# A change to a kernel

A Trainium2 kernel in raw Bass. Each change is traced through the code before it is run; then its result is given, and at the end why.

## The inputs

From the reference program:

~~~python
D_MODEL = 2048
BATCH = 1
SEQ = 256
DEPTH = 1
DEC_BATCH = 8
DEC_SEQ = 1
PAST_LEN = 2048
PAGE_SIZE = 128
D_MIX = D_MODEL
D_HGRN = D_MIX // 2
HGRN_DK = 128
HGRN_DV = 128
HGRN_HEADS = D_HGRN // HGRN_DV
D_FORGET = HGRN_HEADS * HGRN_DK
D_POOL = D_MIX - D_HGRN
POOL_WINDOWS = (2, 4, 8, 16)
N_POOL = len(POOL_WINDOWS)
D_PG = D_POOL // N_POOL
POOL_BUF = max(POOL_WINDOWS) - 1
D_IN = 2 * D_FORGET + 2 * D_HGRN + D_POOL
D_FF = -(-(8 * D_MODEL) // (3 * 256)) * 256
PLE_DIM = 256
CHUNK = 16
EPS = 1e-6
kernel_name = "hymba_hgrn2_multiscale_pool_decoder"
_drawn_inputs = setup_inputs
def setup_inputs(seed: int = 0) -> dict:
    key = jax.random.key(seed)
    ks = jax.random.split(key, 20)
    f32 = jnp.float32
    def nrm(k, shape, scale):
        return jax.random.normal(k, shape, f32) * scale
    def gain(k, shape):
        return 1.0 + 0.02 * jax.random.normal(k, shape, f32)
    return {
        'x_prompt': nrm(ks[0], (BATCH, SEQ, D_MODEL), 1.0),
        'x_sample': nrm(ks[1], (DEC_BATCH, DEC_SEQ, D_MODEL), 1.0),
        'state_hgrn': nrm(ks[2], (DEPTH, DEC_BATCH, HGRN_HEADS, HGRN_DK, HGRN_DV), 0.5),
        'state_pool': nrm(ks[3], (DEPTH, DEC_BATCH, POOL_BUF, D_POOL), 1.0),
        'p_prompt': nrm(ks[4], (DEPTH, BATCH, SEQ, PLE_DIM), 1.0),
        'p_sample': nrm(ks[5], (DEPTH, DEC_BATCH, DEC_SEQ, PLE_DIM), 1.0),
        'g_mix': gain(ks[6], (DEPTH, D_MODEL)),
        'w_in': nrm(ks[7], (DEPTH, D_MODEL, D_IN), D_MODEL ** -0.5),
        'lb_logits': nrm(ks[8], (DEPTH, D_FORGET), 0.5),
        'g_head': gain(ks[9], (DEPTH, HGRN_DV)),
        'w_pool': nrm(ks[10], (DEPTH, N_POOL, D_PG, D_PG), D_PG ** -0.5),
        'pool_scale': gain(ks[11], (DEPTH, D_POOL)),
        'w_out': nrm(ks[12], (DEPTH, D_MIX, D_MODEL), D_MIX ** -0.5),
        'g_ffn': gain(ks[13], (DEPTH, D_MODEL)),
        'w_gate_up': nrm(ks[14], (DEPTH, D_MODEL, 2 * D_FF), D_MODEL ** -0.5),
        'w_down': nrm(ks[15], (DEPTH, D_FF, D_MODEL), D_FF ** -0.5),
        'w_ple': nrm(ks[16], (DEPTH, PLE_DIM, D_MODEL), PLE_DIM ** -0.5),
        'g_ple': gain(ks[17], (DEPTH, D_MODEL)),
        'w_ple_gate': nrm(ks[18], (DEPTH, D_MODEL, D_MODEL), D_MODEL ** -0.5),
        'g_final': gain(ks[19], (D_MODEL,)),
    }
def setup_inputs(seed=0):
    import zlib
    import numpy as np
    out = dict(_drawn_inputs(seed))
    spreads = {}
    factors = {'g_head': 7.106, 'pool_scale': 5.444, 'g_ffn': 4.746, 'g_ple': 7.438, 'g_final': 2.91}
    for name, (base, spread) in spreads.items():
        noise = np.random.default_rng([zlib.crc32(name.encode()), seed]).standard_normal(out[name].shape)
        drawn = base * np.exp(spread * noise) if base else spread * noise
        out[name] = __import__('jax').numpy.asarray(drawn.astype(out[name].dtype))
    for name, factor in factors.items():
        out[name] = (out[name] * factor).astype(out[name].dtype)
    return out
~~~

## The kernel

This version passes the check below. Parts that the changes do not touch are left out, as marked.

~~~python
from contextlib import ExitStack
import numpy as np
import concourse.bass as bass
from concourse import mybir
ALU = mybir.AluOpType
ACT = mybir.ActivationFunctionType
F32 = mybir.dt.float32
F16 = mybir.dt.float16
U8 = mybir.dt.uint8
P = 128
D = 2048
KT = D // P
# ... lines 13 to 28 left out
TPG = COLS // P
RAW_SLOTS = 4
HL_SLOTS = 8
AHEAD = 4
WSCALE = 1024.0
NSCALE = 8.0
HSCALE = 0.25
# ... lines 36 to 38 left out
C_H = 1.0 / (WSCALE * HSCALE)
# ... lines 40 to 49 left out
class Stage:
    def __init__(self, prev, groups, bpg, closed=False, vstep=None, after_pad=0, dmas=1,
                 narrow=False, by_block=False, tpg=TPG):
        self.dmas, self.narrow = dmas, narrow
        self.groups, self.bpg, self.closed, self.after_pad = groups, bpg, closed, after_pad
# ... lines 55 to 61 left out
        self.b_end = self.b0 + groups * bpg
        self.v_end = self.v0 + groups * self.vstep
        closings = groups * (bpg if closed else 1)
# ... lines 65 to 67 left out
        self.l_end = [self.l0[s] + groups * self.per[s] * dmas for s in range(RAW_SLOTS)]
# ... lines 69 to 86 left out
    def one_tile(self, i):
        return self.narrow and isinstance(i, int) and i == self.groups - 1
# ... lines 89 to 106 left out
S_DOWN = Stage(S_FFN, D // 256, FT // 4, vstep=FT // 4 + 1, by_block=True, tpg=2)
S_GATE = Stage(S_DOWN, 4, 8, after_pad=1, narrow=True)
NBLOCKS = S_GATE.b_end
# ... lines 110 to 199 left out
def build(nc, io):
    with ExitStack() as ctx:
        def sb(name, shape, dt=F32):
            return ctx.enter_context(nc.sbuf_tensor(name, shape, dt))
        def sem(name):
            return ctx.enter_context(nc.semaphore(name))
# ... lines 206 to 220 left out
        h_all = hid[:, :].rearrange("p (k t) -> p k t", t=TOK)
# ... lines 222 to 246 left out
        y_blk = big[:, 5 * D // 2:5 * D // 2 + 12 * SEQ].rearrange("p (c m k f) -> p c m k f", c=3, m=8, f=32)
        y_rows = nc.dram_tensor("y_rows", (3, 32, 8, COLS), F32, kind="Internal").ap()
        h_smp, y_smp = (big[:, 2 * D + n * P:2 * D + (n + 1) * P] for n in range(2))
        pd_hi = big[:, 0:HEADS * TOK // 2].bitcast(F16).rearrange("p (k t) -> p k t", t=TOK)
        pd_lo = big[:, HEADS * TOK // 2:HEADS * TOK].bitcast(F16).rearrange("p (k t) -> p k t", t=TOK)
        scores = mix[:, 0:1024].rearrange("p (a h t) -> p a h t", a=2, h=4)
        k_end16 = mix[:, 1536:2560].bitcast(F16).rearrange("p (n h a d) -> p n h a d", n=2, h=4, a=2)
        v16 = mix[:, 2560:3584].bitcast(F16).rearrange("p (n h a v) -> p n h a v", n=2, h=4, a=2)
        sc16 = xe[:, 4160:5696].bitcast(F16).rearrange("p (n a h t) -> p n a h t", n=2, a=3, h=4)
        kv_smp = xe[:, 0:512].bitcast(F16).rearrange("p (s h j d) -> p s h j d", s=2, h=2, j=2)
        buf_tok = xe[0:NSAMP * POOL_BUF, 1024:2048]
        WPAD = 16
        win = [xe[:, 2048 + 544 * n:2592 + 544 * n].rearrange("p (h t) -> p h t", h=2) for n in range(2)]
        u_last = xe[0:POOL_BUF + NSAMP, 3136:4160]
        kv_wide = [xe[:, n:n + 1024].bitcast(F16).rearrange("p (s c r) -> p s c r", s=2, r=32) for n in (3136, 1024)]
        sb_sum = sb("sb_sum", [P, 8, NSAMP])
        state = sb("state", [P, 2, NSAMP, P])
        s16 = sb("s16", [P, 2, NSAMP, P], F16)
        t16 = mix[:, :].bitcast(F16).rearrange("p (h f q t) -> p h f q t", h=2, f=4, t=HALF_T)
        s_hi = (s16[:, 0], xe[:, 512:1024].bitcast(F16).rearrange("p (b v) -> p b v", b=NSAMP))
        s_lo = (s16[:, 1], mix[:, 3584:4096].bitcast(F16).rearrange("p (b v) -> p b v", b=NSAMP))
        q16 = sb("q16", [P, HEADS, NSAMP, 2], F16)
        s_final = sb("s_final", [P, 4, P])
        o_tok = sb("o_tok", [P, HEADS, 2, P])
        s_sum = [x.bitcast(F16).rearrange("p (f h q c) -> p f h q c", f=4, h=2, c=P)
                 for x in (state[:].rearrange("p h b v -> p (h b v)"), o_tok[:].rearrange("p h a v -> p (h a v)"))]
        gate_t = sb("gate_t", [P, TPG, TOK])
        a32 = sb("a32", [P, 2, TOK])
        tg32 = sb("tg32", [P, 2, TOK])
        dt16 = [x.bitcast(F16) for x in (mix[:, :], big[:, 2 * FFW:2 * FFW + 4 * TOK], spare[:, 660:660 + 4 * TOK])]
        dt16 += [s16[:].rearrange("p a b v -> p (a b v)")[:, 0:4 * TOK]]
        dt16 += [x.rearrange("p a t -> p (a t)").bitcast(F16) for x in (a32[:], tg32[:], gate_t[:, 0:2])]
        dt16 = [x.rearrange("p (h f q t) -> p h f q t", h=2, f=4, t=HALF_T) for x in dt16]
        ident = sb("ident", [P, P])
        ones = sb("ones", [P, P])
        ident16 = sb("ident16", [P, P], F16)
        masks = sb("masks", [P, MASKS], U8)
        rcnt = sb("rcnt", [P, 4, 16])
        win_sel = sb("win_sel", [NSAMP * POOL_BUF, 4, NSAMP])
        vec = sb("vec", [P, NVEC])
        gm8 = sb("gm8", [P, KT])
        gf8 = sb("gf8", [P, KT])
        gh8 = sb("gh8", [P, 1])
        ps8 = sb("ps8", [P, 8])
        lbt = sb("lbt", [P, 4, 8])
        nomlb = sb("nomlb", [P, 8])
        ss = sb("ss", [P, 3])
        rs = sb("rs", [P, 3])
        rt = sb("rt", [P, HEADS * 2])
        ss_o = sb("ss_o", [P, HEADS, 2])
        rs_o = sb("rs_o", [P, HEADS, 2])
        o_smp = sb("o_smp", [P, HEADS, NSAMP])
        o_sq = sb("o_sq", [P, HEADS, NSAMP])
# ... lines 300 to 306 stand in the diff
        ss10, rs10, nt10 = (gate_t[:, n, 0:2 + NSAMP] for n in range(3))
        sq_act, sq_dve = gate_t[:, 3, 0:2], gate_t[:, 3, 8:10]
        xs_sq = mix[:, 0:KT * NSAMP].rearrange("p (k b) -> p k b", b=NSAMP)
        xs_n = mix[:, KT * NSAMP:2 * KT * NSAMP].rearrange("p (k b) -> p k b", b=NSAMP)
        xs_ssq = mix[:, 2 * KT * NSAMP:2 * KT * NSAMP + NSAMP]
        idle16 = hi[:, HL_SLOTS - 1, 0:TOK]
        acc = ctx.enter_context(nc.psum_tensor("acc", [P, TPG, 512], F32))
        wrk = ctx.enter_context(nc.psum_tensor("wrk", [P, JOB_BANKS, 512], F32))
        es_bank = JOB["es"] % JOB_BANKS
        third = [wrk[:, (es_bank + n) % JOB_BANKS, :] for n in (1, 2)]
        class Sums:
            def __init__(self, half, last=False):
                self.pair = acc[:, 2 * half:2 * half + 2, 0:TOK]
                self.a, self.b, self.c = acc[:, 2 * half, :], acc[:, 2 * half + 1, :], third[half]
                self.p1, self.p5, self.p7 = (self.c[:, n * HALF_T:(n + 1) * HALF_T] for n in range(3))
                self.p2, self.p3, self.p6 = (self.a[:, n * HALF_T:(n + 1) * HALF_T] for n in range(3))
                self.p4 = self.b[:, 0:HALF_T]
                if last:
                    self.p6, self.p7 = self.p7, self.p6
        banks = [Sums(0), Sums(1)]
        last_banks = Sums(1, last=True)
        landed = [sem(f"landed{s}") for s in range(RAW_SLOTS)]
        hi_done, lo_done, used = sem("hi_done"), sem("lo_done"), sem("used")
        acc_done, acc_free = sem("acc_done"), sem("acc_free")
        gate_ready = sem("gate_ready")
        job_done = sem("job_done")
        drained = {"act": sem("drained_act"), "dve": sem("drained_dve")}
        x_in = [sem("x_in0"), sem("x_in1"), sem("x_in_smp")]
        id_in, c_in, v_in, p_in, buf_in = sem("id_in"), sem("c_in"), sem("v_in"), sem("p_in"), sem("buf_in")
        state_in = [sem("state_in0"), sem("state_in1")]
        state_out = [sem("state_out0"), sem("state_out1")]
        stored, buf_stored = sem("stored"), sem("buf_stored")
        const_ready, idle_ready, xq_ready, ns_ready = sem("const_ready"), sem("idle_ready"), sem("xq_ready"), sem("ns_ready")
        xs_ready, ns_hi = sem("xs_ready"), sem("ns_hi")
        x_blk_in, masks_ready, x_ready = sem("x_blk_in"), sem("masks_ready"), sem("x_ready")
        sq_ready, mean_ready, rstd_ready, xn_ready = sem("sq_ready"), sem("mean_ready"), sem("rstd_ready"), sem("xn_ready")
        n_hi_ready, n_ready, n_odd = sem("n_hi_ready"), sem("n_ready"), sem("n_odd")
        q16_ready, s_hi_ready, s_lo_ready = sem("q16_ready"), sem("s_hi_ready"), sem("s_lo_ready")
        lev_ready, tot_ready, zero_ready = sem("lev_ready"), sem("tot_ready"), sem("zero_ready")
        tok_hi, sc_ready = sem("tok_hi"), sem("sc_ready")
        sf_out = sem("sf_out")
        pool_ready, pd_hi_ready, pd_ready = sem("pool_ready"), sem("pd_hi_ready"), sem("pd_ready")
        mix_tmp, mix_hi, mix_ready = sem("mix_tmp"), sem("mix_hi"), sem("mix_ready")
        chain = sem("chain")
        esum_ready, hsq_ready, diag_ready = sem("esum_ready"), sem("hsq_ready"), sem("diag_ready")
        out_chain, ffn_chain, down_chain, gate_chain = (sem(n) for n in ("out_chain", "ffn_chain", "down_chain", "gate_chain"))
# ... lines 353 to 358 stand in the diff
        ff_ready, hg_ready, xn_o = sem("ff_ready"), sem("hg_ready"), sem("xn_o")
        t_ready, sum_ready, p1_ready, up_chain, ff_hi_ready = (
            sem(n) for n in ("t_ready", "sum_ready", "p1_ready", "up_chain", "ff_hi_ready"))
        down_sums, down_p1, h_ready, nh_ready = (sem(n) for n in ("down_sums", "down_p1", "h_ready", "nh_ready"))
        half_done = sem("half_done")
        named = {"used": used, "acc_done": acc_done}
        def ntmp(k):
            return (a32, tg32)[k % 4 // 2][:, k % 2, :]
        def y_bank(eng, name):
            eng.wait_ge(job_done, job_value(name))
            return wrk[:, JOB[name] % JOB_BANKS, :]
        def y_cols(c):
            return slice(Y_GROUPS[c][0] * P, (Y_GROUPS[c][-1] + 1) * P)
        def late_bank(n, cols):
            return n if cols is LATE_COLS else n - LATE_TILES[0]
        def wait_tile(eng, st, i, n, j=0):
            name, value = st.tile_done(i, n, j)
            eng.wait_ge(named[name], value)
        def rows(ap):
            return ap.rearrange("o (k p) n -> p (o k) n", p=P)
        w_in, w_out, w_ple, w_down, w_gate = (rows(io[n]) for n in ("w_in", "w_out", "w_ple", "w_down", "w_ple_gate"))
        w_gu = io["w_gate_up"].rearrange("o (k p) (s n) -> p (o k) s n", p=P, s=2)
        w_pool = io["w_pool"].rearrange("o g (k p) n -> p (o g) k n", p=P)
        def y_turns(queue, c):
            queue.wait_ge(y_turned, 2 * (c + 1))
            for q in range(4):
                dst = y_rows[c].rearrange("r m (k q f) -> q r (m k) f", q=4, f=32)[q]
                src = y_blk[32 * q:32 * q + 32, c].rearrange("r m k f -> r (m k) f")
                queue.dma_start(dst, src).then_inc(y_out[c], 16)
            queue.wait_ge(y_out[c], 16 * 4)
            for a in range(2):
                for m in range(4):
                    queue.dma_start(y_tok[32 * m:32 * m + 32, a, y_cols(c)], y_rows[c, :, 4 * a + m, :]).then_inc(y_in[c], 16)
        block = ctx.enter_context(nc.Block())
        @block.sync
        def _(sp):
            def load(st, i, j, src, first=False):
                if not first:
                    sp.wait_ge(lo_done, st.block(i, j) - st.raw_before(i, j) + 1)
                s = st.raw_slot(j)
                dst = raw[:, s, :]
                if st.dmas == 2:
                    dst = dst.rearrange("p (k s n) -> p k s n", k=BLOCK_KT, s=2)
                    for half in range(2):
                        sp.dma_start(dst[:, :, half, :], src[:, :, half, :]).then_inc(landed[s], 16)
                    return
                if len(src.shape) == 3:
                    dst = dst.rearrange("p (k n) -> p k n", k=src.shape[1])
                elif len(src.shape) == 4:
                    dst = dst.rearrange("p (g k n) -> p g k n", g=src.shape[1], k=src.shape[2])
                sp.dma_start(dst, src).then_inc(landed[s], 16)
            def std(w):
                return lambda i, j: w[:, 2 * j:2 * j + 2, bass.ds(i * COLS, COLS)]
# ... lines 412 to 417 left out
            for i in range(S_IN.groups):
# ... lines 419 to 433 left out
            with sp.Fori(0, S_FFN.groups) as i:
                for j in range(8):
                    load(S_FFN, i, j, gate_up(i, j))
            with sp.Fori(0, S_DOWN.groups) as i:
                for j in range(S_DOWN.bpg):
                    load(S_DOWN, i, j, w_down[:, 4 * j:4 * j + 4, bass.ds(i * 256, 256)])
            for j in range(8):
                load(S_GATE, 0, j, std(w_gate)(0, j))
            with sp.Fori(1, S_GATE.groups - 1) as i:
                for j in range(8):
                    load(S_GATE, i, j, std(w_gate)(i, j))
            for j in range(8):
                load(S_GATE, S_GATE.groups - 1, j, one_tile(w_gate)(S_GATE.groups - 1, j))
# ... lines 447 to 463 left out
        def _(pool):
# ... lines 465 to 484 left out
            def x_blocks(ns):
                for n in ns:
# ... lines 487 to 523 left out
        def _(act):
            def split(st, i, j, half=0):
                act.wait_ge(landed[st.raw_slot(j)], 16 * st.landed(i, j))
                b = st.block(i, j)
                if not (isinstance(b, int) and b < HL_SLOTS):
                    act.wait_ge(used, b - st.hl_before(i, j) + 1)
                nc.scalar.activation(hi[:, st.hl_slot(j, half), :], raw[:, st.raw_slot(j), :], ACT.Copy,
                                     scale=WSCALE).then_inc(hi_done, 1)
            def gates(st, i, ns, c, j=0, reuse=False):
                for n in ns:
                    if reuse:
                        act.wait_ge(acc_free, st.tile(i, n) - (TPG - 1))
                    wait_tile(act, st, i, n, j)
                    if st is S_IN and IN_KIND[i] == "f":
                        head, tail, smp = pieces(gate_t[:, n, :])
                        nc.scalar.activation(head, acc[:, n, 0:P], ACT.Sigmoid, scale=c)
                        nc.scalar.activation(backwards(tail), acc[:, n, P:SEQ], ACT.Sigmoid, scale=c)
                        nc.scalar.activation(smp, acc[:, n, SEQ:TOK], ACT.Sigmoid, scale=c).then_inc(gate_ready, 1)
                        continue
                    nc.scalar.activation(gate_t[:, n, :], acc[:, n, 0:TOK], ACT.Sigmoid, scale=c).then_inc(gate_ready, 1)
            def group(st, i, evac, nxt=None, between=None, done=AHEAD, late=0):
                for j in range(done, st.bpg):
                    split(st, i, j)
                    if between and j == AHEAD + 1:
                        between()
                if nxt is None:
                    for j in range(AHEAD - late):
                        split(st, i + 1, j)
                else:
                    for j in range(min(AHEAD, nxt.bpg)):
                        split(nxt, 0, j)
                evac()
                for j in range(AHEAD - late, AHEAD):
                    split(st, i + 1, j)
# ... lines 558 to 563 left out
            for a in range(2):
# ... lines 565 to 567 left out
                nc.scalar.activation(junk[:, 0:HALF_D], x_tok[:, a, 0:HALF_D], ACT.Square, accum_out=sq_act[:, a:a + 1])\
# ... lines 569 to 593 left out
            def evict_in(i):
                if i in IN_GATED:
                    if i in (3, 6):
                        act.wait_ge(acc_free, TPG * i)
                    gates(S_IN, i, range(TPG), C_N)
# ... lines 599 to 624 left out
            def quad_part(c, r):
# ... lines 626 to 644 left out
                elif r in (20, 21):
# ... lines 646 to 650 left out
                    for h in range(2):
                        for a in range(2):
                            nc.scalar.activation((a32, tg32)[h][:, a, 0:P], o_ps[:, h, a, :], ACT.Square, scale=C_T,
# ... lines 654 to 678 left out
            def mix_high(j):
                act.wait_ge(mix_tmp, j + 1)
                nc.scalar.activation(m_hi[:, 2 * j:2 * j + 2, 0:SEQ], (a32, tg32)[j % 2][:, :, 0:SEQ], ACT.Copy)\
# ... lines 682 to 688 left out
            def square_h(i):
                for n in range(TPG):
                    act.wait_ge(acc_free, S_OUT_P[i].tile(0, n) + 1)
                    act.wait_ge(out_chain, i * TPG + (n + 1))
                    nc.scalar.activation(gate_t[:, n, :], h_all[:, i * TPG + n, :], ACT.Square).then_inc(hsq_ready, 1)
# ... lines 694 to 741 left out
                    act.wait_ge(xn_ready, X_SCALED + k + 1)
                    nc.scalar.activation(n_hi[:, k, :], ntmp(k), ACT.Copy).then_inc(n_hi_ready, 1)
            for j in (6, 7):
                split(S_FFN0, 0, j)
            for j in range(AHEAD - 1):
                split(S_FFN, 0, j)
            gates(S_FFN0, 0, range(2), C_FFN)
            split(S_FFN, 0, AHEAD - 1)
            def ff_high(i):
                act.wait_ge(ffn_chain, i + 1)
                nc.scalar.activation(ff_hi[:, bass.ds(i * 2, 2), :], a32[:], ACT.Copy).then_inc(ff_hi_ready, 1)
            def ffn_group(i, nxt, i_nxt):
                split(S_FFN, i, 4)
                ff_high(i)
                for j in range(5, 8):
                    split(S_FFN, i, j)
                act.wait_ge(used, S_FFN.block(i, 3) + 1)
                for n in range(2):
                    nc.scalar.activation(gate_t[:, n, :], acc[:, n, 0:TOK], ACT.Sigmoid, scale=C_FFN).then_inc(gate_ready, 1)
                for j in range(AHEAD):
                    split(nxt, i_nxt, j)
                act.wait_ge(used, S_FFN.block(i, 7) + 1)
                nc.scalar.activation(comb[:, 0:HALF_T], banks[1].p1, ACT.Copy).then_inc(p1_ready, 1)
            with act.Fori(0, S_FFN.groups - 1) as i:
                ffn_group(i, S_FFN, i + 1)
            ffn_group(S_FFN.groups - 1, S_DOWN, 0)
            def next_high(i):
                act.wait_ge(h_ready, i + 1)
                at = bass.ds(i * 2, 2)
                nc.scalar.activation(n_hi[:, at, :], h_all[:, at, :], ACT.Copy, scale=HSCALE).then_inc(nh_ready, 1)
            def down_group(i, half, nxt, first=False):
                for j in range(4, S_DOWN.bpg):
                    split(S_DOWN, i, j, half)
                    if first and j == 4:
                        ff_high(S_FFN.groups)
                    if first and j == 5:
                        act.wait_ge(mean_ready, 5)
                        nc.scalar.activation(rstd_bc, rstd_bc, ACT.Sqrt).then_inc(rstd_ready, 1)
                    if not first and j == 7:
                        next_high(i - 1)
                for j in range(AHEAD):
                    if nxt is S_DOWN:
                        split(S_DOWN, i + 1, j, 1 - half)
                    else:
                        split(nxt, 0, j)
                if not first:
                    act.wait_ge(used, S_DOWN.block(i, S_DOWN.bpg - 1) + (1 if nxt is S_DOWN else 0))
                    nc.scalar.activation(comb[:, 0:HALF_T], banks[half].p1, ACT.Copy).then_inc(down_p1, 1)
            down_group(0, 0, S_DOWN, first=True)
            down_group(1, 1, S_DOWN)
            with act.Fori(1, S_DOWN.groups // 2 - 1) as i:
                down_group(i * 2, 0, S_DOWN)
                down_group(i * 2 + 1, 1, S_DOWN)
# ... lines 795 to 814 stand in the diff
            nc.scalar.activation(rs[:, 1:3], rs[:, 1:3], ACT.Sqrt).then_inc(rstd_ready, 1)
            late_sigmoid(2, LAST_COLS, 3)
            act.wait_ge(rs_final, 1)
            nc.scalar.activation(y_tok[:, 1, Y_LATE:], y_bank(act, "yp_3_1"), ACT.Copy, scale=rs[:, 1:2])\
                .then_inc(drained["act"], 1)
            nc.scalar.activation(y_smp, y_bank(act, "yq")[:, 0:P], ACT.Copy, scale=rs[:, 2:3]).then_inc(drained["act"], 1)
            late_sigmoid(3, LAST_COLS, 4)
            act.wait_ge(mean_ready, 7)
            nc.scalar.activation(rs[:, 0:1], rs[:, 0:1], ACT.Sqrt).then_inc(rstd_ready, 1)
            act.wait_ge(rs_final, 2)
            nc.scalar.activation(y_tok[:, 0, Y_LATE:], y_bank(act, "yp_3_0"), ACT.Copy, scale=rs[:, 0:1])\
                .then_inc(drained["act"], 1)
            act.wait_ge(drained["act"], drain_of("yp_3_0")[1])
            act.dma_start(io["y_prompt"][0, 0:P, Y_LATE:], y_tok[:, 0, Y_LATE:]).then_inc(stored, 16)
        @block.vector
        def _(dve):
            links = [0]
            stt, ts, tt = nc.vector.scalar_tensor_tensor, nc.vector.tensor_scalar, nc.vector.tensor_tensor
            def link(ins):
                if isinstance(ins, str):
                    dve.wait_ge(drained["dve"], drain_of(ins)[1])
                    return
                links[0] += 1
                ins.then_inc(chain, 1)
                dve.wait_ge(chain, links[0])
            def split(st, i, j, half=0):
                dve.wait_ge(hi_done, st.block(i, j) + 1)
                stt(lo[:, st.hl_slot(j, half), :], raw[:, st.raw_slot(j), :], WSCALE, hi[:, st.hl_slot(j, half), :],
                    ALU.mult, ALU.subtract).then_inc(lo_done, 1)
            def group(st, i, evac, nxt=None, between=None, done=AHEAD, late=0):
                later = [(st, i, j) for j in range(done, st.bpg)]
                later += [(st, i + 1, j) for j in range(AHEAD - late)] if nxt is None else \
                    [(nxt, 0, j) for j in range(min(AHEAD, nxt.bpg))]
                for n, s in enumerate(later):
                    split(*s)
                    if between:
                        between(n)
                evac()
                for j in range(AHEAD - late, AHEAD):
                    split(st, i + 1, j)
            def wait_job(name):
                dve.wait_ge(job_done, job_value(name))
            def newton(r, v, tmp):
                link(stt(tmp, r, -0.5, r, ALU.mult, ALU.mult))
                link(tt(tmp, tmp, v, ALU.mult))
                return stt(r, tmp, 1.5, r, ALU.add, ALU.mult)
            def token_rstd(name, n):
                ts(ss[:, 0:2], bank(name)[:, 0:2], 1.0 / D, EPS, ALU.mult, ALU.add)
                link(drain(ts(ss[0:NSAMP, 2:3], bank(name)[0:NSAMP, 2:3], 1.0 / D, EPS, ALU.mult, ALU.add), name))
                nc.vector.reciprocal(rs[:], ss[:]).then_inc(mean_ready, 1)
                dve.wait_ge(rstd_ready, n)
                return newton(rs[:], ss[:], rt[:, 0:3])
            def rstd_row(name, n):
                link(drain(ts(h_sq, bank(name)[:, 0:TOK], 1.0 / D, EPS, ALU.mult, ALU.add), name))
                nc.vector.reciprocal(rstd_bc, h_sq).then_inc(mean_ready, 1)
                dve.wait_ge(rstd_ready, n)
                return newton(rstd_bc, h_sq, tg32[:, 0, :])
# ... lines 872 to 887 left out
            x_s = h_all[:, :, SEQ:TOK]
# ... lines 889 to 1124 left out
            def mix_part(j):
# ... lines 1126 to 1128 left out
                stt((a32, tg32)[j % 2][:, :, 0:SEQ], bank(f"ot_{j}").rearrange("p (h t) -> p h t", h=2), gh8[:, 0:1],
                    sg_all[:, 2 * j:2 * j + 2, 0:SEQ], ALU.mult, ALU.mult).then_inc(mix_tmp, 1)
            def mix_low(j, done):
                dve.wait_ge(mix_hi, done)
                dve.wait_ge(mix_tmp, j + 1)
                drain(tt(m_lo[:, 2 * j:2 * j + 2, 0:SEQ], (a32, tg32)[j % 2][:, :, 0:SEQ],
# ... lines 1135 to 1146 left out
            def out_tiles(st, i):
                for n in range(TPG):
                    wait_tile(dve, st, 0, n)
                    h = h_all[:, i * TPG + n, :]
                    stt(h, acc[:, n, 0:TOK], C_N, h, ALU.mult, ALU.add).then_inc(acc_free, 1)
            def out_sums(i):
                for n in range(TPG):
                    dve.wait_ge(hsq_ready, i * TPG + (n + 1))
                    dve.wait_ge(out_chain, i * TPG + (TPG + n))
                    tt(h_ssq, h_ssq, gate_t[:, n, :], ALU.add).then_inc(out_chain, 1)
            for b in range(MIX_END):
# ... lines 1158 to 1232 left out
                if b in range(X_TURN_AT, X_TURN_AT + KT // 2):
                    ks = slice(2 * (b - X_TURN_AT), 2 * (b - X_TURN_AT) + 2)
                    dve.wait_ge(x_blk_in, 16 * 4 * (SEQ // 32))
                    nc.vector.transpose(h_all[:, ks, 0:SEQ], x_blk[:, ks, :]).then_inc(x_ready, 1)
                if b == POOL_AT + 2:
                    nc.vector.memset(h_ssq, 0.0).then_inc(out_chain, TPG)
# ... lines 1239 to 1249 left out
            for k in range(KT + 2):
                if k < KT:
# ... lines 1252 to 1257 left out
                    n_part = stt(ntmp(k), h_all[:, k, :], gf8[:, k:k + 1], bank("hb")[:, 0:TOK], ALU.mult, ALU.mult)
# ... lines 1259 to 1265 left out
            def gate_ffn(g):
                dve.wait_ge(gate_ready, g * 2 + (SIG_FFN + 2))
                stt(tg32[:], acc[:, 0:2, 0:TOK], C_FFN, gate_t[:, 0:2, :], ALU.mult, ALU.mult).then_inc(acc_free, 2)
            def evac_ffn0():
                gate_ffn(0)
                dve.wait_ge(acc_free, S_FFN0.tile(0, 2))
                for n in range(2):
                    wait_tile(dve, S_FFN0, 0, 2 + n)
                    last = stt(a32[:, n, :], acc[:, 2 + n, 0:TOK], C_FFN, tg32[:, n, :], ALU.mult, ALU.mult)
# ... lines 1275 to 1287 left out
            def up_ffn(i):
# ... lines 1289 to 1292 left out
                stt(a32[:], comb2, C_FFN, tg32[:], ALU.mult, ALU.mult).then_inc(ffn_chain, 1)
            def ff_low(i):
                dve.wait_ge(ff_hi_ready, i + 1)
                at = bass.ds(i * 2, 2)
                tt(ff_lo[:, at, :], a32[:], ff_hi[:, at, :], ALU.subtract).then_inc(ff_ready, 1)
# ... lines 1298 to 1365 left out
            def ffn_group(i, nxt, i_nxt, between=None):
# ... lines 1367 to 1381 left out
                for j in range(AHEAD):
                    split(nxt, i_nxt, j)
                    if between and j == 1:
                        between()
# ... lines 1386 to 1390 left out
            with dve.Fori(0, KT - 1) as i:
                ffn_group(i, S_FFN, i + 1, lambda: square_e(i + 1))
            with dve.Fori(KT - 1, S_FFN.groups - 1) as i:
                ffn_group(i, S_FFN, i + 1)
            ffn_group(S_FFN.groups - 1, S_DOWN, 0)
# ... lines 1396 to 1400 left out
            def next_low(i):
                dve.wait_ge(nh_ready, i + 1)
                at = bass.ds(i * 2, 2)
                stt(n_lo[:, at, :], h_all[:, at, :], HSCALE, n_hi[:, at, :], ALU.mult, ALU.subtract).then_inc(n_ready, 2)
# ... lines 1405 to 1421 left out
            def down_evac(i, half):
                h = h_all[:, bass.ds(i * 2, 2), :]
# ... lines 1424 to 1427 left out
            def first_evac():
                h = h_all[:, 0:2, :]
# ... lines 1430 to 1433 left out
            def last_evac():
                i = S_DOWN.groups - 1
                h = h_all[:, 2 * i:2 * i + 2, :]
                dve.wait_ge(down_p1, i)
                combine_last(last_banks, (i - 1) * 3)
                nc.vector.memset(h_ssq, 0.0)
                dve.wait_ge(acc_free, S_DOWN.tile(i, 2))
                stt(h, comb2, C_FF, h, ALU.mult, ALU.add).then_inc(h_ready, 1)
            def down_first():
                split(S_DOWN, 0, 4)
                ff_low(S_FFN.groups)
                split(S_DOWN, 0, 5)
                sum_of_e()
                for j in range(6, 10):
                    split(S_DOWN, 0, j)
                for f in range(2):
                    for n in range(len(T_LATE)):
                        token_sums_down(f, T_LATE, n)
                split(S_DOWN, 0, 10)
                split(S_DOWN, 1, 0, 1)
                for f in range(2, 4):
                    for n in range(len(T_LATE)):
                        token_sums_down(f, T_LATE, n)
                split(S_DOWN, 1, 1, 1)
                scale_e(0)
                for j in range(2, AHEAD):
                    split(S_DOWN, 1, j, 1)
            def down_group(i, half, nxt=None, evac=None):
                def sums(u, fs=range(3)):
                    for f in fs:
                        down_sum(i, half, u, f)
                def ahead(j):
                    if nxt:
                        split(nxt, 0, j)
                    else:
                        split(S_DOWN, i + 1, j, 1 - half)
                sums(0)
                split(S_DOWN, i, 4, half)
                if evac:
                    evac()
                else:
                    down_evac(i - 1, 1 - half)
                split(S_DOWN, i, 5, half)
                sums(1)
                for j in range(6, 9):
                    split(S_DOWN, i, j, half)
                sums(2, (0,))
                next_low(i - 1)
                split(S_DOWN, i, 9, half)
                sums(2, (1, 2))
                split(S_DOWN, i, 10, half)
                sums(3)
                ahead(0)
                scale_e(i)
                for j in range(1, AHEAD):
                    ahead(j)
            down_first()
            down_group(1, 1, evac=first_evac)
            with dve.Fori(1, S_DOWN.groups // 2 - 1) as i:
                down_group(i * 2, 0)
                down_group(i * 2 + 1, 1)
# ... lines 1495 to 1522 stand in the diff
                for n in range(2):
                    dve.wait_ge(hg_ready, c * TPG + (2 * n + 2))
                    of = h_all[:, c * TPG + 2 * n:c * TPG + 2 * n + 2, 0:SEQ].rearrange("p k (m f) -> p k m f", f=32)
                    to = y_blk[:, c, :, 2 * n:2 * n + 2, :].rearrange("p m k f -> p k m f")
                    nc.vector.transpose(to, of).then_inc(y_turned, 1)
            group(S_GATE, 0, lambda: (dve.wait_ge(e_ready, KT), evac_gate(0)),
                  between=lambda n: next_low(S_DOWN.groups - 1) if n == 1 else None)
            for i in range(1, S_GATE.groups - 1):
                group(S_GATE, i, lambda: evac_gate(i), between=lambda n: (gained(i - 1), turned(i - 1)) if n == 5 else None)
            last_gate = S_GATE.groups - 1
            def late_tile(n, cols, sig, at, summed):
                dve.wait_ge(tail_sig, sig)
                h, t, sq = tile_of(h_all, last_gate, n)[:, cols], tg32[:, 0, cols], h_sq[:, cols]
                stt(t, gate_t[:, n, cols], one(g_ple, last_gate, n), tile_of(e_all, last_gate, n)[:, cols],
                    ALU.mult, ALU.mult).then_inc(tail_chain, 1)
                dve.wait_ge(tail_chain, at + 1)
                tt(h, h, t, ALU.add).then_inc(tail_chain, 1)
                dve.wait_ge(tail_chain, at + 2)
                tt(sq, h, h, ALU.mult).then_inc(tail_chain, 1)
                if summed:
                    dve.wait_ge(tail_chain, at + 3)
                    tt(h_ssq[:, cols], h_ssq[:, cols], sq, ALU.add).then_inc(tail_chain, 1)
            def late_gain(n, toks):
                h = tile_of(h_all, last_gate, n)[:, toks]
                ts(h, h, one(g_fin, last_gate, n), None, ALU.mult).then_inc(hg_part, 1)
            def late_rstd(name, at, n, cols, value):
                v, r = ss[:, cols], rs[:, cols]
                wait_job(name)
                link(drain(ts(v, bank(name)[:, 0:n], 1.0 / D, EPS, ALU.mult, ALU.add), name))
                nc.vector.reciprocal(r, v).then_inc(mean_ready, 1)
                dve.wait_ge(rstd_ready, at)
                newton(r, v, rt[:, 0:n]).then_inc(rs_final, 1)
                dve.wait_ge(rs_final, value)
            def scaled(a, cols):
                ts(y_tok[:, a, cols], y_tok[:, a, cols], rs[:, a:a + 1], None, ALU.mult).then_inc(y_scaled, 1)
            split(S_GATE, last_gate, 4)
# ... lines 1559 to 1571 stand in the diff
            both = [x[:, SEQ:TOK].unsqueeze(2).to_broadcast([P, NSAMP, KT]) for x in (h_ssq, h_sq)]
            tt(smp_sums.rearrange("p (b k) -> p b k", k=KT), both[0], both[1], ALU.add).then_inc(tail_chain, 1)
            late_gain(2, slice(P, SEQ))
            dve.wait_ge(tail_chain, 6)
            late_gain(3, slice(P, SEQ))
            tt(h_smp.rearrange("p (b k) -> p b k", k=KT), h_all[:, :, SEQ:TOK].rearrange("p k b -> p b k"),
               g_fin.unsqueeze(1).to_broadcast([P, NSAMP, KT]), ALU.mult).then_inc(hg_part, 1)
            late_rstd("ya", 7, 2, slice(1, 3), 1)
            for c in range(len(Y_GROUPS)):
                dve.wait_ge(y_in[c], 16 * 8)
            scaled(1, slice(0, Y_EARLY))
            scaled(1, slice(Y_EARLY, Y_LATE))
            late_tile(2, LAST_COLS, 3, 8, True)
            late_gain(2, LAST_COLS)
            late_tile(3, LAST_COLS, 4, 12, False)
            late_gain(3, LAST_COLS)
            late_rstd("yb", 8, 1, slice(0, 1), 2)
            scaled(0, slice(0, Y_CUT))
            scaled(0, slice(Y_CUT, Y_LATE))
        @block.tensor
        def _(pe):
            mm = nc.tensor.matmul
            def first_block(small):
                for kk in range(BLOCK_KT):
                    pe.wait_ge(drained["dve"], drain_of(f"n1_{kk}")[1])
                    for n in range(TPG):
                        out, cols = acc[:, n, 0:TOK], slice(kk * COLS + n * P, kk * COLS + (n + 1) * P)
                        mm(out, hi[:, 0, cols], n_hi[:, kk, :], start=kk == 0, stop=False)
                        mm(out, hi[:, 0, cols], n_lo[:, kk, :], start=False, stop=False)
                        last = mm(out, lo[:, 0, cols], n_hi[:, kk, :], start=False, stop=False)
                        if kk:
                            next(small, None)
                last.then_inc(used, 1)
                for _ in small:
                    pass
            def stream(st, i, x_hi, x_lo, ready=None, layout=None, sigmoid_frees=False, woven=None, blocks=None):
                for j in range(blocks or st.bpg):
                    pe.wait_ge(lo_done, st.block(i, j) + 1)
                    if ready:
                        ready(j)
                    small = woven(j) if woven else iter(())
                    narrow = st.one_tile(i)
                    if st is S_IN and j == 0 and i == 0:
                        first_block(small)
                        continue
                    for n in (j // 2,) if narrow else range(TPG):
                        if j == 0 or st.closed or (narrow and j % 2 == 0):
                            t = st.tile(i, n, j)
                            if st is S_IN and IN_KIND[i - 1] == "f":
                                pe.wait_ge(gate_ready, TPG * IN_GATED.index(i - 1) + n + 1)
                            elif sigmoid_frees:
                                pe.wait_ge(gate_ready, t - (S_GATE.t0 - SIG_GATE) - (TPG - 1))
# ... lines 1624 to 1895 left out
            for i in range(1, S_IN.groups):
# ... lines 1897 to 1913 left out
            def token_sums(name, summed, value):
                out = job(name)
                pe.wait_ge(summed, value)
                for n in range(3):
                    m = P if n < 2 else NSAMP
                    last = mm(out[0:m, n:n + 1], h_ssq[:, n * P:n * P + m], ones[:, 0:1], start=True, stop=True)
# ... lines 1920 to 1979 left out
            with pe.Fori(0, S_FFN.groups) as i:
# ... lines 1981 to 2022 left out
            with pe.Fori(1, S_DOWN.groups // 2 - 1) as i:
                down_group(i * 2, 0)
                down_group(i * 2 + 1, 1)
            down_group(S_DOWN.groups - 2, 0)
            down_group(S_DOWN.groups - 1, 1, final=True)
            stream(S_GATE, 0, n_hi, n_lo, ready=lambda j: pe.wait_ge(n_ready, KT // 2 + 2 * j + 2))
            with pe.Fori(1, S_GATE.groups - 1) as i:
                stream(S_GATE, i, n_hi, n_lo, sigmoid_frees=True)
            last_gate = S_GATE.groups - 1
            stream(S_GATE, last_gate, n_hi, n_lo, sigmoid_frees=True, blocks=2 * LATE_TILES[0])
            def late_pass(n, cols, small):
                out = acc[:, late_bank(n, cols), cols]
                pe.wait_ge(gate_ready, SIG_GATE + last_gate * TPG + (n + 1 - TPG if cols is LATE_COLS else n - 1))
                for j in (2 * n, 2 * n + 1):
                    pe.wait_ge(lo_done, S_GATE.block(last_gate, j) + 1)
                    for kk in range(8):
                        kt, slot = 8 * (j % 2) + kk, S_GATE.hl_slot(j)
# ... lines 2040 to 2052 left out
            def late_sums():
                out = job("ya")
                pe.wait_ge(tail_chain, 8)
                for src in (h_ssq, h_sq):
                    mm(out[:, 0:1], src[:, P:SEQ], ones[:, 0:1], start=src is h_ssq, stop=src is h_sq)
# ... lines 2058 to 2060 left out
                for n, k in enumerate(range(12, 16)):
                    if k >= 14:
                        pe.wait_ge(hg_part, k - 13)
                    last = nc.tensor.transpose(out[:, n * P:(n + 1) * P], h_all[:, k, P:SEQ], ident[:])
# ... lines 2065 to 2074 left out
            def last_turns(ks):
                for k in ks:
                    last = nc.tensor.transpose(turns[:, (k - 12) * P:(k - 11) * P], h_all[:, k, 0:P], ident[:])
# ... lines 2078 to 2083 left out
            mm(sums[:, 0:1], h_ssq[:, LAST_COLS], ones[:, 0:1], start=True, stop=False)
# ... lines 2085 to 2088 left out
            mm(sums[:, 0:1], h_sq[:, LAST_COLS], ones[:, 0:1], start=False, stop=True).then_inc(job_done, 1)
# ... lines 2090 to 2128 left out
~~~

## The check

Each version is built for the chip and then run in the instruction-level simulator with its race detector on. The run must end, and the outputs must be finite and agree with the reference within bounds. A version can fail by a data race, a semaphore race, a deadlock, NaN or inf, wrong values, a read of memory that it has not written, or a refusal by the build. The simulator fills memory that was never written with NaN and refuses most reads of bytes that still belong to an earlier tile. The race detector takes semaphore waits and drains, with what follows from them, as order. Queue order serves between TensorE's matmuls and transposes, except in the row-tile case below; on another engine it does not order a compute instruction's write after an earlier compute instruction's read, whatever the distance. It also counts as data races, when nothing orders them, two engines on one PSUM bank and 32-partition quadrant, reads included; two matmuls from different row tiles of one tiling mode into one bank and quadrant; and two Pool instructions in which different Q7 cores both read or both write the same 16 partitions, the cores being counted from each operand's start partition. A wait on an engine's compute instruction covers its earlier compute instructions. Most reads of SBUF or PSUM bytes last written under another tensor's name are refused, padding included.

## Change 1, to the kernel above

~~~diff
--- before.py
+++ after.py
@@ -300,7 +300,7 @@
         o_ms = sb("o_ms", [P, HEADS, NSAMP])
         pt_hi = sb("pt_hi", [P, 2, TOK], F16)
         pt_lo = sb("pt_lo", [P, 2, TOK], F16)
-        h_sq, h_ssq = a32[:, 0, :], a32[:, 1, :]
+        h_sq, h_ssq, h_sq1 = a32[:, 0, :], a32[:, 1, :], tg32[:, 1, :]
         k_pack = a32[:].rearrange("p a t -> p (a t)")[:, 0:4 * P].rearrange("p (h t) -> p h t", h=4)
         rstd_bc, smp_sums = gate_t[:, TPG - 1, :], gate_t[:, 0, 0:P]
         diag, diag_smp = tg32[:, 0, 0:SEQ], tg32[0:NSAMP, 1, 0:NSAMP]
@@ -353,6 +353,7 @@
         e_rstd, e_ready, osq_ready, kv4_ready, xn_bc, rs_final = sem("e_rstd"), sem("e_ready"), sem("osq_ready"), sem("kv4_ready"), sem("xn_bc"), sem("rs_final")
         y_scaled = sem("y_scaled")
         y_turned = sem("y_turned")
+        gate_sq, gate_sum_done = sem("gate_sq"), sem("gate_sum_done")
         y_out, y_in = ([sem(f"{n}{c}") for c in range(3)] for n in ("y_out", "y_in"))
         tail_acc, tail_sig, tail_chain, hg_part = sem("tail_acc"), sem("tail_sig"), sem("tail_chain"), sem("hg_part")
         rs0_ready, xn_act, packed = sem("rs0_ready"), sem("xn_act"), sem("packed")
@@ -795,20 +796,27 @@
             down_group(S_DOWN.groups - 2, 0, S_DOWN)
             down_group(S_DOWN.groups - 1, 1, S_GATE)
             act.wait_ge(e_ready, KT)
-            group(S_GATE, 0, lambda: gates(S_GATE, 0, range(TPG), C_H), between=lambda: next_high(S_DOWN.groups - 1))
-            with act.Fori(1, S_GATE.groups - 1) as i:
-                group(S_GATE, i, lambda: gates(S_GATE, i, range(TPG), C_H, reuse=True))
+            def squares(i, ns=range(TPG)):
+                for n in ns:
+                    act.wait_ge(gate_chain, i * TPG + n + 1)
+                    if i or n >= 2:
+                        act.wait_ge(gate_sum_done, i * TPG + n - 1)
+                    nc.scalar.activation((h_sq, h_sq1)[n % 2], h_all[:, i * TPG + n, :], ACT.Square).then_inc(gate_sq, 1)
+            group(S_GATE, 0, lambda: (gates(S_GATE, 0, range(TPG), C_H), squares(0)), between=lambda: next_high(S_DOWN.groups - 1))
+            for i in range(1, S_GATE.groups - 1):
+                group(S_GATE, i, lambda: (gates(S_GATE, i, range(TPG), C_H, reuse=True), squares(i)))
             last = S_GATE.groups - 1
             def late_sigmoid(n, cols, value):
                 act.wait_ge(tail_acc, value)
                 src = acc[:, late_bank(n, cols), cols]
                 nc.scalar.activation(gate_t[:, n, cols], src, ACT.Sigmoid, scale=C_H).then_inc(tail_sig, 1)
-            split(S_GATE, last, 4)
-            split(S_GATE, last, 5)
+            for j in range(4, 7):
+                split(S_GATE, last, j)
             gates(S_GATE, last, (0,), C_H, reuse=True)
-            split(S_GATE, last, 6)
             split(S_GATE, last, 7)
+            squares(last, (0,))
             gates(S_GATE, last, (1,), C_H, reuse=True)
+            squares(last, (1,))
             late_sigmoid(2, LATE_COLS, 1)
             late_sigmoid(3, LATE_COLS, 2)
             act.wait_ge(mean_ready, 6)
@@ -1495,28 +1503,35 @@
             down_group(S_DOWN.groups - 2, 0)
             down_group(S_DOWN.groups - 1, 1, nxt=S_GATE)
             last_evac()
-            def gate_tile(i, n, summed=True):
+            def gate_tile(i, n):
                 dve.wait_ge(gate_ready, i * TPG + (SIG_GATE + n + 1))
+                if i or n:
+                    dve.wait_ge(gate_chain, i * TPG + n)
                 h = tile_of(h_all, i, n)
                 stt(tg32[:, 0, :], gate_t[:, n, :], one(g_ple, i, n), tile_of(e_all, i, n),
                     ALU.mult, ALU.mult).then_inc(acc_free, 1)
                 dve.wait_ge(acc_free, S_GATE.tile(i, n) + 1)
                 tt(h, h, tg32[:, 0, :], ALU.add).then_inc(gate_chain, 1)
-                dve.wait_ge(gate_chain, (i * TPG + n) * 3 + 1)
-                tt(h_sq, h, h, ALU.mult).then_inc(gate_chain, 1)
-                if summed:
-                    dve.wait_ge(gate_chain, (i * TPG + n) * 3 + 2)
-                    tt(h_ssq, h_ssq, h_sq, ALU.add).then_inc(gate_chain, 1)
+            def gate_sum(i, n):
+                dve.wait_ge(gate_sq, i * TPG + n + 1)
+                if i or n:
+                    dve.wait_ge(gate_sum_done, i * TPG + n)
+                tt(h_ssq, h_ssq, (h_sq, h_sq1)[n % 2], ALU.add).then_inc(gate_sum_done, 1)
             def evac_gate(i):
-                for n in range(TPG):
+                gate_tile(i, 0)
+                gate_tile(i, 1)
+                for n in range(2, TPG):
+                    gate_sum(i, n - 2)
                     gate_tile(i, n)
+                gate_sum(i, 2)
+                gate_sum(i, 3)
             at, n = VEC_AT["g_ple"]
             g_ple = vec[:, at:at + n]
             gf = VEC_AT["g_final"][0]
             g_fin = vec[:, gf:gf + KT]
             def gained(i, ns=range(TPG)):
                 for n in ns:
-                    dve.wait_ge(gate_chain, (i * TPG + n) * 3 + 2)
+                    dve.wait_ge(gate_sq, i * TPG + n + 1)
                     h = tile_of(h_all, i, n)[:, 0:SEQ]
                     ts(h, h, one(g_fin, i, n), None, ALU.mult).then_inc(hg_ready, 1)
             def turned(c):
@@ -1559,13 +1574,15 @@
             gained(last_gate - 1)
             split(S_GATE, last_gate, 5)
             turned(last_gate - 1)
+            split(S_GATE, last_gate, 6)
             gate_tile(last_gate, 0)
-            split(S_GATE, last_gate, 6)
             split(S_GATE, last_gate, 7)
+            gate_tile(last_gate, 1)
+            gate_sum(last_gate, 0)
             gained(last_gate, (0,))
-            gate_tile(last_gate, 1)
+            gate_sum(last_gate, 1)
             gained(last_gate, (1,))
-            dve.wait_ge(gate_chain, (last_gate * TPG + 2) * 3)
+            dve.wait_ge(gate_sum_done, last_gate * TPG + 2)
             late_tile(2, LATE_COLS, 1, 0, True)
             late_tile(3, LATE_COLS, 2, 4, False)
             dve.wait_ge(tail_chain, 7)
~~~

### Trace

1. Hunks in diff order.
 - Names: `h_sq1 = tg32[:, 1, :]` joins `h_sq` (`a32[:, 0, :]`) and `h_ssq` (`a32[:, 1, :]`).
 - Semaphores `gate_sq` and `gate_sum_done` are added.
 - ACT: `squares` is added; the middle gate groups leave `act.Fori` for a Python loop; the last group's splits, gates and squares are reordered.
 - DVE: `gate_tile` loses the square and sum, and `gate_chain` now rises by 1 per tile instead of 3. `gate_sum` is added, `evac_gate` interleaves the two, and `gained` waits on `gate_sq`.
 - DVE last group: reordered, with the final wait now `gate_sum_done`.

2. Legality of operands. The new ACT instruction reads `h_all[:, k, :]` and writes `a32[:, 0, :]` or `tg32[:, 1, :]`, all fp32 SBUF of TOK columns. The new sum takes SBUF operands at partition 0 on VectorE. `ACT.Square` is a function the kernel already uses. No tensor is added, so no space sum is due, and the semaphores grow by two.

3. Counts for tile k = 4i + n.
 - `gate_tile` increments `gate_chain` once, to k+1. Square k waits `gate_chain >= k+1` and raises `gate_sq` to k+1.
 - Sum k waits `gate_sq >= k+1` and, for k > 0, `gate_sum_done >= k`, then raises it to k+1.
 - Square k for k >= 2 waits `gate_sum_done >= k-1`, which is sum k-2, the last reader of the buffer with the same parity.
 - k=2: waits 1, sum 0 has read `h_sq`. k=6: waits 5, sum 4. k=13: waits 12, sum 11, which covers more than is needed.
 - Does any buffer get rewritten before its read? No: parity n%2 equals k%2, and the count names the exact reader.

4. First-use hazards of `h_sq1`. Earlier writers and readers of `tg32[:, 1, :]` include the FFN product, `mix` parts and the `dt16` view that PE can read in the down phase. Square 1 waits `gate_chain >= 2`; a wait on a DVE compute instruction covers DVE's earlier compute instructions. ACT has also waited in `wait_tile` for S_GATE tiles from PE, later in PE's order than all down matmuls. ACT's own old reads of `a32` in `ff_high` are followed by `ff_hi_ready`, waited on by DVE in `ff_low`, and then by the `gate_chain` wait. In the gate phase the printed DVE code uses only `tg32[:, 0, ...]` otherwise, so the new half is free.

5. `h_ssq` start. `memset(h_ssq, 0.0)` in `last_evac` carries no increment. Is it ordered before sum 0? Sum 0 waits `gate_sq >= 1`, raised after ACT's wait on `gate_chain >= 1`, an increment of a DVE instruction issued after the memset. The chain is closed. Later sums wait on the preceding sum.

6. `tg32[:, 0, :]` on DVE. Tile k's `stt` rewrites what tile k-1's `tt` reads; VectorE queue order does not serve for that. The added `dve.wait_ge(gate_chain, i * TPG + n)` is k, exactly the completion of tile k-1's `tt`. For k=0 no such wait stands, but the `gate_ready` wait and the preceding down evacuation are unchanged in form. The `tt` waits `acc_free >= tile+1`, as before, for the product.

7. `h_all` hazards. ACT reads tile k after its `tt` completes. `gained` rewrites columns 0:SEQ after `gate_sq >= k+1`, so after the square's read and, transitively, after the `tt` write. `turned` still waits `hg_ready`. Sample columns are not touched by `gained`, and their later read follows the tail waits.

8. Progress in group 0.
 - ACT: splits 4..7, splits of the next 0..3, gates 0..3, squares 0..3.
 - DVE: the same splits, tile 0, tile 1, sum 0, tile 2, sum 1, tile 3, sum 2, sum 3.
 - Sum 0 needs square 0, which needs tile 0. Square 2 needs sum 0 and tile 2, and tile 2 stands after sum 0. Square 3 needs sum 1 and tile 3. No edge points backward.
 - Middle group i=1: `gates(..., reuse=True)` waits for `acc_free` values from evac 0, all incremented by `gate_tile` calls of group 0. DVE's splits 4..7 need `hi_done`, which ACT issues after squares(0); those need only DVE's evac 0, earlier in its stream. `gained(0)` at n == 5 waits at most `gate_sq` 4, complete.
 - PE needs `lo_done`, and `gate_ready` from the gates before the squares, and waits directly on neither new semaphore.

9. The Fori removal. Does an integer i change a formula? `one_tile` is true only for integer i == 3. Gates run here with i = 1, 2, so their tile waits are the wide ones. `split(st, i + 1, j)` now gets an integer 3, as DVE's existing loop and the existing `split(S_GATE, last, 4)` also do. The bodies of `block`, `landed` and `hl_before` are left out; nothing printed makes the integer form differ. The lambdas run inside the same trip, so their captured i is right.

10. Last group.
 - ACT: splits 4, 5, 6, gate 0, split 7, square 12, gate 1, square 13, late sigmoids.
 - DVE: split 4, gained(2), split 5, turned(2), split 6, tile 12, split 7, tile 13, sum 12, gained, sum 13, gained.
 - Split 6 on DVE needs ACT's split 6, which precedes gate 0. Tile 12 needs gate 0. ACT's square 12 needs `gate_chain` 13 and `gate_sum_done` 11; evac 2 gave 12. Split 7 on DVE needs ACT's split 7, before square 12. Tile 13 needs gate 1, after square 12, which depends on tile 12 alone. Square 13 needs 14 and 12. Everything advances.
 - Raw slots: split 7 waits for a load that needs `lo_done` of block 3, done in group 2's look-ahead. PE's narrow tiles 0 and 1 need blocks 0..3 only.

11. Handover to `late_tile`. The wait `gate_sum_done >= 14` is met: 12 sums from three groups plus two. It names the last sum, covering the `tt` of tile 13, the reads of `h_sq` and `h_sq1`, and the last `h_ssq` write. `late_tile` then writes `tg32[:, 0, cols]` and `h_sq[:, cols]` with no reader outstanding; ACT's square 12 is before sum 12. `late_sigmoid` rewrites `gate_t` columns of tiles 2 and 3, whose group-2 reads are covered by ACT's `gate_chain` 13 wait.

12. Stale consumers of `gate_chain`. A surviving wait at an old tripled value, such as 42, would hang, since the maximum is 14. All printed waits are converted; printed tail PE waits use `tail_chain`, `hg_part`, `gate_ready` and `lo_done`. Hidden PE lines cannot be tested and carry no verdict.

13. Semaphore order and values. Each new semaphore has one incrementing engine and only rises. ScalarE squares are fp32; the Trainium skill gives Square a 1 ULP table budget, so the sum of squares barely moves. Mathematically, 14 full tiles are summed as before and the late tiles are unchanged.

14. Weighing. The riskiest access is ACT overwriting `h_sq`/`h_sq1` while DVE may still be summing it; `act.wait_ge(gate_sum_done, i * TPG + n - 1)` closes it. The next is `gained` scaling h under the square's read, closed by `gate_sq`. No fault was found in the printed lines; the forecast is a pass, with the leftover risk in unseen `gate_chain` users.

Verdict before the run: it passes the check (chance of passing: 88 in 100).

### Result

The version passed the check. It also gave the right result on a Trainium2 chip.

## Why change 1 passed

A near version failed with a data race:

~~~text
RaceCondition: Single-core race (core 0)
READ(a32) without proper synchronization with prior op WRITE(a32) which is DVE instruction #1459, but this READ is only synchronized with DVE instructions through #1458.
Prior Instruction I-4433 : DVE TensorTensor wait:S[gate_sq]>=3 out=[dt.float32@a32_set+264:[[528, 128], [1, 264]]] in=[dt.float32@a32_set+264:[[528, 128], [1, 264]], dt.float32@a32_set:[[528, 128], [1, 264]]] op=AluOpType.add  update:S[gate_sum_done]++1
[cut]
~~~

From that version to this one:

~~~diff
--- before.py
+++ after.py
@@ -1515,4 +1515,6 @@
             def gate_sum(i, n):
                 dve.wait_ge(gate_sq, i * TPG + n + 1)
+                if i or n:
+                    dve.wait_ge(gate_sum_done, i * TPG + n)
                 tt(h_ssq, h_ssq, (h_sq, h_sq1)[n % 2], ALU.add).then_inc(gate_sum_done, 1)
             def evac_gate(i):
~~~

The fragile place is the running sum in `h_ssq`, read and rewritten in place by every `gate_sum`. `evac_gate` ends with `gate_sum(i, 2)` and `gate_sum(i, 3)` side by side. The checker does not let VectorE queue order make one sum's write visible to the next sum's read, so a wait must reach the preceding sum.

`dve.wait_ge(gate_sum_done, i * TPG + n)` does that: sum 3 waits for 3, which sum 2 supplies.

The near version lacks the line. There sum 3 waits only on `gate_sq` 4. Square 3 itself waited for `gate_chain` 4 and `gate_sum_done` 2, so it proves sum 1 and tile 3, not sum 2. The message names the unprotected write: a TensorTensor add with `S[gate_sq]>=3`, output at a32+264 (`h_ssq`), which is sum 2. The reader is cut off; likely it is sum 3.

Sums 0 and 1 were ordered even there, because the `acc_free` wait of the tile between them covers the earlier sum.

The deciding rule comes from the message and the stated check. The Trainium skill agrees: the Vector pipeline flush does not make a same-engine read-after-write safe, and a semaphore does. The near version on a chip: not run.

The trace in hindsight. The forecast was right. Steps 3 and 5 decided it, with "waits `gate_sq >= k+1` and, for k > 0, `gate_sum_done >= k`" and "Later sums wait on the preceding sum". They cover the adjacent pair, though without singling out sums 2 and 3.

Step 3 is false in one place: for k=13 it says the wait "covers more than is needed". The wait is 12, met by sum 11, exactly the last reader of `h_sq1` before square 13.

Step 9 rested on the left-out bodies of `block`, `landed` and `hl_before`, and step 12 on hidden PE lines. The passing run settles both doubts, and the chip run gave the right result.

To carry over. When a VectorE accumulation loses its per-step chain because part of the work moves to ScalarE, check each adjacent pair of in-place sums. Of VectorE's work, the ScalarE producer's semaphore proves only what ScalarE itself had waited for, so the preceding sum needs its own wait, a later VectorE instruction that is waited on, or an explicit drain between the sums.
